# A change to a kernel

A Trainium2 kernel in raw Bass. Each change is traced through the code before it is run; then its result is given, and at the end why.

## The inputs

From the reference program:

~~~python
D_MODEL = 2048
BATCH = 1
SEQ = 128
DEPTH = 1
DEC_BATCH = 1
DEC_SEQ = 128
PAST_LEN = 128
GRID_W = 64
GLA_W = D_MODEL // 2
CONV_W = D_MODEL - GLA_W
GLA_HEADS = 4
DV_HEAD = GLA_W // GLA_HEADS
DK_HEAD = DV_HEAD // 2
GLA_DK = GLA_HEADS * DK_HEAD
GATE_RANK = 16
GATE_TAU = 16.0
CHUNK = 64
CONV_K = 31
N_EXPERTS = 16
N_GROUPS = 4
EXPERTS_PER_GROUP = N_EXPERTS // N_GROUPS
TOP_K = 2
MOE_FF = D_MODEL // 2
EXPERT_BLOCK = 128
DEEPNORM_ALPHA = (2 * DEPTH) ** 0.25
DEEPNORM_BETA = (8 * DEPTH) ** -0.25
EPS = 1e-5
V_START = 2 * GLA_DK
V_END = V_START + GLA_W
SPLIT_POINTS = (GLA_DK, 2 * GLA_DK, V_END, V_END + GLA_W, V_END + GLA_W + GATE_RANK, V_END + GLA_W + 2 * GATE_RANK)
IN_COLS = SPLIT_POINTS[-1] + 2 * CONV_W
kernel_name = 'hybrid_gla_conformer_moe_diffusion_step'
~~~

The reference program's inputs, by name, type and shape:

~~~text
x_prompt: float32 [1, 128, 2048]
x_sample: float32 [1, 128, 2048]
state_gla: float32 [1, 1, 2, 4, 128, 256]
c: float32 [1, 2048]
c_ctx: float32 [2048]
w_mod: float32 [1, 2048, 12288]
b_mod: float32 [1, 12288]
w_in: float32 [1, 2048, 5152]
w_gate_up: float32 [1, 2, 16, 512]
b_gate: float32 [1, 2, 512]
gla_norm_g: float32 [1, 1024]
w_dw: float32 [1, 31, 1024]
b_dw: float32 [1, 1024]
conv_ln_g: float32 [1, 1024]
conv_ln_b: float32 [1, 1024]
w_out: float32 [1, 2048, 2048]
ln1_g: float32 [1, 2048]
ln1_b: float32 [1, 2048]
ln2_g: float32 [1, 2048]
ln2_b: float32 [1, 2048]
w_router: float32 [2048, 16]
b_router: float32 [16]
w_e_gate: float32 [1, 16, 2048, 1024]
w_e_up: float32 [1, 16, 2048, 1024]
w_e_down: float32 [1, 16, 1024, 2048]
~~~

## The kernel

This version passes the check below. Parts that the changes do not touch are left out, as marked.

~~~python
from contextlib import ExitStack
import concourse.bass as bass
from concourse import mybir
ALU = mybir.AluOpType
ACT = mybir.ActivationFunctionType
F32 = mybir.dt.float32
I32 = mybir.dt.int32
U32 = mybir.dt.uint32
AX = mybir.AxisListType
P = 128
G = 2
D = 2048
KT = D // P
BANK = 512
NQ = D // BANK
HEADS, DK, DV = 4, 128, 256
# ... lines 17 to 30 left out
SLOTS = 8
DEEP = 12
UNIT = 2048
SEG_UNITS = KT
PASS_UNITS = 8
PASSES_IN = 5
PASS_COL = (4128, 3104, 0, 1024, 2048)
# ... lines 38 to 47 stand in the diff
C_SUM = C_SEL + 8 * P
# ... lines 49 to 53 left out
def hybrid_step(nc, x_prompt, x_sample, state_gla, c, c_ctx, w_mod, b_mod, w_in, w_gate_up, b_gate,
# ... lines 55 to 57 left out
    with ExitStack() as ctx:
# ... lines 59 to 61 left out
        def sem(name):
            return ctx.enter_context(nc.semaphore(name))
        ps = [ctx.enter_context(nc.psum_tensor(f"bank{i}", [P, BANK], F32)) for i in range(8)]
        ring = sb("ring", [P, SLOTS, UNIT])
        xres = sb("xres", [P, G, D])
        hT = sb("hT", [P, KT, G * P])
        arena = sb("arena", [P, 5 * 2048])
        work = sb("work", [P, 10720])
# ... lines 70 to 78 left out
        rt = sb("rt", [P, 14, 32])
        extra = sb("extra", [P, 4, NE * MAX_EXTRA])
        steps = sb("steps", [P, 5, NSTEP + 1], I32)
        def part(t, at, *dims):
            n = 1
            for d in dims:
                n *= d
            v = t[:, at:at + n]
            if len(dims) == 2:
                return v.rearrange("p (a b) -> p a b", a=dims[0])
            if len(dims) == 3:
                return v.rearrange("p (a b c) -> p a b c", a=dims[0], b=dims[1])
            return v
        modrow = part(late, 0, 4, BANK)
        lnrow = part(late, UNIT, 2, BANK)
        condT = part(late, UNIT + 1024, KT, 32)
# ... lines 95 to 105 left out
        wgu = part(arena, 5120, 2, BANK)
# ... lines 107 to 109 left out
        h2 = part(arena, 0, G, D)
        g2b = part(arena, 4096, G, D)
        g1b = part(arena, 4096, G, D)
        yf = part(arena, 8192, D)
        kTt = part(work, 0, 2, HEADS, P)
        kdec = part(work, 1024, 2, BANK)
        attnT = part(work, 2048, 2, HEADS, P)
        qTt = part(work, 3072, 2, HEADS, P)
        smid = part(work, 4096, 2, HEADS, DV)
        sig = part(work, 4096, G, 1024)
        s0 = part(work, 6144, 2, HEADS, DV)
# ... lines 121 to 127 stand in the diff
        XT = part(work, 0, KT, CAP)
        hs = part(work, 2048, 2, BANK)
        hh = part(work, 3072, 2, BANK)
        lng = part(work, 4096, D)
        lnb = part(work, 6144, D)
        junk = part(work, 8192, BANK)
        hT8 = part(work, 8192, FT, P)
        hTs = part(work, 8192, 4, 2 * ONE)
        places = part(work, 9216, 4 * P)
        place3 = part(work, 10560, P)
        hTs3 = part(work, 8704, 4, 2 * ONE)
# ... lines 139 to 147 left out
        before = const[:, C_BEFORE:C_BEFORE + P]
# ... lines 149 to 158 left out
        slot = [sem(f"slot{i}") for i in range(DEEP)]
        used = sem("weights_used")
        s_zero = sem("zeroed")
        s_const, s_rows, s_tap, s_wz, s_wgu, s_s0, s_wr, s_bmod, s_ln, s_lnb, s_ln2 = [
            sem(n) for n in ("const_in", "rows_in", "taps_in", "wz_in", "wgu_in", "s0_in", "router_in",
                             "bmod_in", "ln1_in", "ln1_bcast_in", "ln2_bcast_in")]
        s_sum = sem("sum_columns_in")
        s_cond, s_ident, cond_ps = [sem(n) for n in ("cond_in", "ident_in", "cond_ps")]
        s_x = [sem("x_prompt_in"), sem("x_sample_in")]
        silu_c = sem("cond_silu")
        rows_ps, tap_ps, cond_rdy, tap_rdy, xpos = [sem(n) for n in (
            "rows_ps", "tap_ps", "cond_ready", "tap_ready", "pos_added")]
        xT_ps, xT_ev, part_ev, col_ps, bcol_rdy, col_rdy, h_dve, h_act = [sem(n) for n in (
# ... lines 172 to 177 stand in the diff
        uT_ps, uT_ev, conv_c, back_ps, back_var, back_sd, back_ev = [sem(n) for n in (
            "uT_ps", "uT_evacuated", "conv_chain", "conv_back_ps", "conv_var", "conv_sd", "conv_normed")]
        a_ps, a_exp, a_rdy, at_ps, at_ev, kv_ps, kv_ev, kv2_ps, o_ps, o_sq, o_rdy = [sem(n) for n in (
            "decays_ps", "decays_exp", "qk_decayed", "attn_ps", "attn_masked", "kv_ps", "state_mid", "kv2_ps",
            "o_ps", "o_rms", "o_ready")]
        fin_rdy, state_out = sem("final_state_ready"), sem("state_out")
        yT_ps, yT_ev, cT_ps, cT_ev = [sem(n) for n in ("yT_ps", "yT_evacuated", "cT_ps", "cT_evacuated")]
        g1_in, mod2_in, row2, g1_row, mod2_row = [sem(n) for n in (
            "g1_broadcast", "ln1_mod_broadcast", "ln1_mod_rows", "g1_rows_kept", "ln1_mod_rows_kept")]
        m_ev, half_out, ln_v, ln_s, xn_rdy, h2_rdy, h2T_ps, h2T_v, h2T_s, lg_ps = [sem(n) for n in (
            "m_evacuated", "out_proj_prompt", "ln1_var", "ln1_sd", "x_normed", "h2_ready", "h2T_ps", "h2T_dve", "h2T_act", "logits_ps")]
        lmax, lexp, sel_rdy, rk_ps, tab_rdy = [sem(n) for n in (
            "logit_max", "logit_exp", "selected", "rank_ps", "steps_ready")]
        dch, ach = sem("dve_chain"), sem("act_chain")
        st_sel, st_gath, st_wTp, st_wN, st_xv, st_cmb, st_add = [sem(n) for n in (
            "step_selected", "step_gather_ps", "step_wT_ps", "step_wT", "step_x", "step_combine_ps", "step_added")]
        bk_a, bk_v, bk_hTp, bk_hT, bk_y = [sem(n) for n in (
            "block_gate", "block_up", "block_hT_ps", "block_hT", "block_y")]
        places_rdy, g2_row, g2_in = [sem(n) for n in ("places_ready", "g2_rows_kept", "g2_broadcast")]
        x1_rdy, added, t_var, t_sd, out_s = [sem(n) for n in (
            "x1_ready", "all_steps_added", "tail_var", "tail_sd", "out_done")]
        t_out = [sem("y_prompt_ready"), sem("y_sample_ready")]
        pch = sem("pool_chain")
        wmod2, win2, wout2 = w_mod[0], w_in[0], w_out[0]
# ... lines 202 to 208 stand in the diff
            eng.wait_ge(tab_rdy, 1)
# ... lines 210 to 222 left out
        block = ctx.enter_context(nc.Block())
# ... lines 224 to 238 stand in the diff
                        unit(ring[:, n % SLOTS, :].rearrange("p (i n) -> p i n", i=4),
                             wmod2[u * 512:(u + 1) * 512, s * D + qb * BANK:s * D + (qb + 1) * BANK]
                             .rearrange("(i p) n -> p i n", i=4))
            def wide_pass(w, col, us=range(PASS_UNITS), seg=None, kt0=0):
                for i, u in enumerate(us):
                    unit(ring[:, n % SLOTS, :].rearrange("p (i n) -> p i n", i=2),
# ... lines 245 to 248 left out
            for qb in range(1, NQ):
# ... lines 250 to 258 left out
            def expert(t, e, first=False):
                for i in range(STEP_UNITS):
                    sl = i % DEEP
                    r = i // 2
                    if i < 16:
                        w = w_e_gate if i % 2 == 0 else w_e_up
                        src = w[0, e, r * 256:(r + 1) * 256, :].rearrange("(i p) n -> p i n", i=2)
                        dst = buffer(sl).rearrange("p (i n) -> p i n", i=2)
                    else:
# ... lines 268 to 280 stand in the diff
            sp.wait_ge(tab_rdy, 2)
            with sp.Fori(0, MAX_EXTRA) as j:
                go = sp.value_load(steps[0:1, 3, bass.ds(j + NE, 1)], min_val=0, max_val=1)
                eo = sp.value_load(steps[0:1, 0, bass.ds(j + NE, 1)], min_val=0, max_val=NE - 1)
                with sp.If(go > 0):
# ... lines 286 to 292 stand in the diff
                for d in range(2):
# ... lines 294 to 305 stand in the diff
            pool.wait_ge(tab_rdy, 2)
            for g in range(G):
                nc.gpsimd.tensor_tensor(xres[:, g, :], xres[:, g, :], lng, ALU.mult).then_inc(pch, 1)
            for g in range(G):
                pool.wait_ge(pch, g + 1)
                nc.gpsimd.tensor_tensor(xres[:, g, :], xres[:, g, :], lnb, ALU.add).then_inc(x1_rdy, 1)
# ... lines 312 to 315 left out
        def _(act):
            n = 0
            def link(ins):
                nonlocal n
                n += 1
                ins.then_inc(ach, 1)
                act.wait_ge(ach, n)
# ... lines 323 to 332 left out
            act.dma_start(rows[56:88, :], r128(b_mod[0, 0:2 * D])).then_inc(s_rows, 16)
# ... lines 334 to 337 left out
            for kt in range(KT):
                q, j = divmod(kt, NQ)
                act.wait_ge(col_rdy, q + 1)
                nc.scalar.activation(hT[:, kt, P:2 * P], hT[:, kt, P:2 * P], ACT.Identity,
                                     bias=modcol[:, 0, q, j, 1:2], scale=modcol[:, 1, q, j, 1:2]).then_inc(h_act, 1)
            act.dma_start(wz, win2[:, Z_COL:Z_COL + 32].rearrange("(k p) n -> p k n", p=P)).then_inc(s_wz, 16)
            act.dma_start(const[:, P:C_SEL], table[:, P:C_SEL]).then_inc(s_const, 16)
# ... lines 345 to 351 stand in the diff
            for i, w in enumerate((ln1_g, ln1_b)):
                for g in range(G):
                    act.dma_start(lnrow[g:97 + g:32, i, :], w[0].rearrange("(q j) -> q j", q=NQ)).then_inc(s_ln, 16)
            for d in range(2):
                act.dma_start(wgu[RANK * d:RANK * d + RANK, d, :], w_gate_up[0, d]).then_inc(s_wgu, 16)
            act.dma_start(wgu[2 * RANK:2 * RANK + 1, :, :], b_gate).then_inc(s_wgu, 16)
            def evac(p, dst, func):
                act.wait_ge(used, pass_end(p))
                for g in range(G):
                    for hf in range(2):
                        nc.scalar.activation(dst[:, g, hf * BANK:(hf + 1) * BANK],
# ... lines 363 to 369 left out
            def gates(g, banks):
                if g == 0:
                    act.wait_ge(gate_rdy, 2)
                for d in range(2):
                    dst = gg[:, g, d, :]
                    act.wait_ge(gate_ps, 2 * (1 - g) + d + 1)
                    nc.scalar.activation(grelu[:, d, :], ps[banks[d]][:, :], ACT.Relu, scale=-1.0).then_inc(gate_out, 1)
                    link(nc.scalar.activation(dst, ps[banks[d]][:, :], ACT.Abs))
                    link(nc.scalar.activation(dst, dst, ACT.Exp, scale=-1.0))
# ... lines 379 to 396 stand in the diff
                for g in range(G):
                    act.dma_start(scratch[place, g].rearrange("(q j) -> q j", q=NQ),
                                  modrow[g:97 + g:32, place, :]).then_inc(signal, 16)
# ... lines 400 to 413 stand in the diff
                                         ACT.Exp).then_inc(a_exp, 1)
# ... lines 415 to 467 left out
            for g in range(G):
                for q in range(NQ):
                    act.dma_start(g2q[32 * q:32 * q + 32, g, :],
                                  scratch[3, g, q * BANK:(q + 1) * BANK].partition_broadcast(32)).then_inc(g2_in, 16)
            act.wait_ge(x1_rdy, 2)
# ... lines 473 to 481 stand in the diff
                act.wait_ge(bk_hTp, t * 3 + 1)
# ... lines 483 to 517 left out
        def _(pe):
            n = 0
            mm = nc.tensor.matmul
            tr = nc.tensor.transpose
            def arrive():
                pe.wait_ge(slot[n % SLOTS], 16 * (n // SLOTS + 1))
# ... lines 524 to 526 left out
            def seg_units(bank, kts):
                nonlocal n
                for kt in kts:
                    arrive()
                    for q in range(NQ):
                        last = mm(ps[bank][seg_slice(q), :], condT[:, kt, :],
# ... lines 533 to 538 stand in the diff
                    if qb:
                        pe.wait_ge(part_ev, 2 * qb - 1 + s)
                    elif s:
                        x_transposed(0)
                    for u in range(4):
                        arrive()
                        for i in range(4):
                            last = mm(ps[4 + s][seg_slice(i), :], condT[:, 4 * u + i, :],
                                      ring[:, n % SLOTS, i * BANK:(i + 1) * BANK], start=(u == 0), stop=(u == 3))
                        last.then_inc(used, 1)
                        n += 1
            def x_transposed(g):
# ... lines 551 to 554 left out
                for b in range(4):
                    if g:
                        pe.wait_ge(xT_ev, b + 1)
                    for i in range(4):
                        kt = 4 * b + i
# ... lines 560 to 571 left out
            def wide_pass(bank, us=range(PASS_UNITS), before=None, after=None):
                nonlocal n
                for u in us:
                    arrive()
                    for i in range(2):
                        kt = 2 * u + i
# ... lines 578 to 584 left out
                    last.then_inc(used, 1)
# ... lines 586 to 612 left out
            pe.wait_ge(col_rdy, NQ)
# ... lines 614 to 616 left out
            def gates(g, banks):
                for d in range(2):
                    mm(ps[banks[d]][:, :], zT[:, g * P:(g + 1) * P], wgu[:, d, :], start=True, stop=True).then_inc(gate_ps, 1)
# ... lines 620 to 629 left out
            for p in range(1, PASSES_IN):
                def free_bank(k):
# ... lines 632 to 639 left out
                    if p == 3 and k == 0:
# ... lines 641 to 655 stand in the diff
                        pe.wait_ge(s_wgu, 48)
# ... lines 657 to 664 stand in the diff
                        else:
                            pe.wait_ge(back_ev, 1)
                        for cc in range(CC):
                            last = tr(ps[BACK_BANKS[g][cc // 4]][:, (cc % 4) * P:(cc % 4 + 1) * P], convacc[:, cc, g, :], ident)
# ... lines 669 to 673 left out
            def segment_part(k):
                seg_units(0, range((0, 3, 6, 9, 12)[k], (3, 6, 9, 12, 16)[k]))
            def decays(gi, g):
# ... lines 677 to 683 stand in the diff
                for d in range(2):
                    for h in range(HEADS):
                        last = mm(ps[2 + d][:, h * P:(h + 1) * P], gg[:, g, d, h * P:(h + 1) * P], incl[d],
                                  start=True, stop=True)
                    last.then_inc(a_ps, 1)
                for d in range(2):
                    mm(ps[4 + d][:, :], rest[d], gg[:, g, d, :], start=True, stop=True).then_inc(a_ps, 1)
                for i in range(2):
                    for h in range(HEADS):
                        last = tr(ps[6 + i][:, h * P:(h + 1) * P], qk[:, g, i * 512 + h * P:i * 512 + (h + 1) * P], ident)
                    last.then_inc(a_ps, 1)
# ... lines 695 to 710 left out
            def outputs(gi, g):
# ... lines 712 to 715 left out
                for h in range(HEADS):
# ... lines 717 to 723 left out
                    for i, (d, ch, st) in enumerate(parts):
                        r = slice(HALF * ch, HALF * ch + HALF)
                        last = mm(o[r, :], qTt[:, d, h, r], st[:, d, h, :], start=False,
# ... lines 727 to 729 left out
            def conv_transposed(i):
# ... lines 731 to 733 left out
                for k in range(4):
# ... lines 735 to 742 stand in the diff
            segment_part(1)
# ... lines 744 to 749 left out
            decays(1, 0)
# ... lines 751 to 757 left out
            for i in range(G * 8):
                g, kt = divmod(i, 8)
# ... lines 760 to 764 left out
            def h2_transposed(g):
                pe.wait_ge(h2_rdy, g + 1)
                for b in range(4):
                    if g:
                        pe.wait_ge((h2T_v, h2T_s)[b % 2], b // 2 + 1)
                    for i in range(4):
                        kt = 4 * b + i
# ... lines 772 to 782 left out
            for g in range(G):
                for u in range(PASS_UNITS):
                    at = (n + u) % SLOTS
                    pe.wait_ge(slot[at], 16 * ((n + u) // SLOTS + 1))
                    for i in range(2):
                        kt = 2 * u + i
# ... lines 789 to 794 left out
                    if g == 1:
                        last.then_inc(used, 1)
# ... lines 797 to 814 left out
            def unit_in(t, i):
                sl = i % DEEP
                pe.wait_ge(slot[sl], t * 32 + 16 * ((PRE_UNITS // SLOTS if sl < SLOTS else 0) + i // DEEP + 1))
# ... lines 818 to 824 left out
            def up(t, *parts, rest=False):
                pe.wait_ge(st_xv, t * 4 + 4)
                for i in range(16):
# ... lines 828 to 841 left out
                    for c0, rows, place in parts:
                        for k in range(2):
                            kt = 2 * (i // 2) + k
# ... lines 845 to 849 left out
                    last.then_inc(used, 1)
                pe.wait_ge(st_sel, t + 2)
            def down(t, *parts):
                pe.wait_ge(bk_hT, t * 2 + 2)
                for i in range(FT):
# ... lines 855 to 861 left out
                    last.then_inc(used, 1)
# ... lines 863 to 871 left out
            def one(t):
# ... lines 873 to 877 left out
                for j in range(G * NQ):
# ... lines 879 to 886 left out
                    mm(ps[j][:, :], wselT[r, g, :], yf[r, g * BANK:(g + 1) * BANK], start=True, stop=True).then_inc(st_cmb, 1)
# ... lines 888 to 903 left out
            def three(t):
# ... lines 905 to 917 left out
                for j in range(G * NQ):
# ... lines 919 to 922 left out
                    mm(ps[j][:, :], wselT3[r, g, :], yf[r, 2 * BANK:3 * BANK], start=False, stop=True).then_inc(st_cmb, 1)
            def four(t):
# ... lines 925 to 936 left out
                for j in range(G * NQ):
                    g, q = divmod(j, NQ)
                    mm(ps[j][:, :], wselT[:, g, :], yf[:, q * BANK:(q + 1) * BANK], start=True, stop=True).then_inc(st_cmb, 1)
# ... lines 940 to 947 left out
        def _(dve):
            n = 0
            v = nc.vector
            def link(ins):
                nonlocal n
                n += 1
                ins.then_inc(dch, 1)
                dve.wait_ge(dch, n)
            link(v.memset(small[:, 63:64], EPS))
            dve.wait_ge(s_zero, 1)
# ... lines 958 to 960 left out
            def part_out(qb, s):
                dve.wait_ge(used, (10 * qb - 2 if qb else 0) + 4 * (s + 1))
# ... lines 963 to 967 left out
            def x_out(g):
                if g:
                    dve.wait_ge(s_x[1], 32)
                    v.tensor_tensor(xres[:, 1, :], xres[:, 1, :], posb, ALU.add).then_inc(xpos, 1)
# ... lines 972 to 982 left out
            v.tensor_scalar(bcol[:, 1], ps[6][:, 72:88].rearrange("p (a c) -> p a c", a=NQ),
                            1.0, None, ALU.add).then_inc(bcol_rdy, 1)
            dve.wait_ge(bcol_rdy, 1)
            dve.wait_ge(xT_ev, 8)
            for qb in range(NQ):
# ... lines 988 to 990 left out
                v.tensor_tensor(modcol[:, :, qb], ps[6][:, 0:16].rearrange("p (s j c) -> p s j c", s=2, j=NQ),
                                bcol[:, :, qb].unsqueeze(3).broadcast_to([P, 2, NQ, G]), ALU.add).then_inc(col_rdy, 1)
                dve.wait_ge(col_rdy, qb + 1)
                for j in range(NQ):
# ... lines 995 to 1000 stand in the diff
            dve.wait_ge(xpos, 1)
            for i in range(4):
                g, hf = divmod(i, 2)
# ... lines 1004 to 1009 stand in the diff
                v.tensor_copy(uT[:, 4 * (i % 2):4 * (i % 2) + 4, g, PAD:PAD + P],
                              ps[U_BANKS[i]][:, :].rearrange("p (c t) -> p c t", c=4)).then_inc(uT_ev, 1)
            dve.wait_ge(uT_ev, 4)
            done = 0
            for c0 in range(0, CC, 2):
                for k in range(TAPS):
                    for cc in (c0, c0 + 1):
                        src = uT[:, cc, :, k:k + P]
                        if k == 0:
                            last = v.tensor_scalar(convacc[:, cc], src, tapT[:, cc, 0:1], tapT[:, cc, TAPS:TAPS + 1],
                                                   ALU.mult, ALU.add)
                        else:
                            dve.wait_ge(conv_c, done - 1)
                            last = v.scalar_tensor_tensor(convacc[:, cc], src, tapT[:, cc, k:k + 1], convacc[:, cc],
# ... lines 1024 to 1029 stand in the diff
                    link(v.bn_stats(stats[:, g, b, :], ps[BACK_BANKS[g][b]][:, :]))
                v.bn_aggr(small[:, 50 + 2 * g:52 + 2 * g], stats[:, g, 0:2, :]).then_inc(back_var, 1)
                dve.wait_ge(back_sd, g + 1)
                link(v.reciprocal(small[:, 34 + g:35 + g], small[:, 32 + g:33 + g]))
                for b in range(2):
                    last = v.tensor_scalar(cn[:, g, b * BANK:(b + 1) * BANK], ps[BACK_BANKS[g][b]][:, :],
# ... lines 1036 to 1038 left out
            def gla(gi, g):
                for d in range(2):
# ... lines 1041 to 1048 left out
                    dve.wait_ge(a_ps, 6 * gi + 6)
                    v.tensor_tensor(kTt[:, d], ps[7][:, :].rearrange("p (h t) -> p h t", h=HEADS), kTt[:, d],
# ... lines 1051 to 1056 stand in the diff
                                      ps[2 + d][:, :].rearrange("p (h t) -> p h t", h=HEADS)).then_inc(at_ev, 1)
                if g == 1:
                    dve.wait_ge(s_s0, 16)
                    dve.wait_ge(cT_ps, 4)
                    for i in range(8):
                        d, h = divmod(i, HEADS)
                        dve.wait_ge(kv_ps, i // 2 + 1)
                        v.scalar_tensor_tensor(smid[:, d, h, :], s0[:, d, h, :], decay[:, d, d, h:h + 1],
                                               ps[4 + i // 2][:, (i % 2) * DV:(i % 2 + 1) * DV],
                                               ALU.mult, ALU.add).then_inc(kv_ev, 1)
                else:
                    dve.wait_ge(kv_ev, 12)
                    for i in range(8):
                        d, h = divmod(i, HEADS)
                        dve.wait_ge(kv2_ps, i // 2 + 1)
                        v.scalar_tensor_tensor(s0[:, d, h, :], smid[:, d, h, :], decay[:, d, 1 - d, h:h + 1],
                                               ps[4 + i // 2][:, (i % 2) * DV:(i % 2 + 1) * DV],
                                               ALU.mult, ALU.add).then_inc(fin_rdy, 1)
# ... lines 1075 to 1080 left out
            def segment_in(s, bank, units):
                dve.wait_ge(used, units)
                v.tensor_tensor(modrow[:, s - 2, :], ps[bank][:, :], modrow[:, s - 2, :], ALU.add).then_inc(seg_dve, 1)
            dve.wait_ge(ev[4], 4)
            gla(0, 1)
            dve.wait_ge(s_bmod, 32)
            segment_in(4, 0, pass_end(4) + 1 + SEG_UNITS)
            gla(1, 0)
            for i in range(4):
                g, b = divmod(i, 2)
                dve.wait_ge(yT_ps, i + 1)
                v.tensor_tensor(hT[:, 4 * b:4 * b + 4, g * P:(g + 1) * P],
                                ps[2 + i][:, :].rearrange("p (k t) -> p k t", k=4),
# ... lines 1094 to 1100 stand in the diff
            dve.wait_ge(g1_in, 32)
            def evacuate(p, g):
                nonlocal n
                for hf in range(2):
# ... lines 1105 to 1108 left out
                    dve.wait_ge(m_ev, 4 * p + 2 * g + hf + 1)
# ... lines 1110 to 1123 stand in the diff
                dve.wait_ge(ln_s, g + 1)
# ... lines 1125 to 1129 left out
                v.scalar_tensor_tensor(h2[:, g, :], h2[:, g, :], small[:, 42 + g:43 + g], B2b[:, g, :],
                                       ALU.mult, ALU.add).then_inc(h2_rdy, 1)
# ... lines 1132 to 1144 left out
            v.tensor_scalar(places[:, 3 * P:4 * P], iota, float(CAP), None, ALU.add).then_inc(places_rdy, 1)
# ... lines 1146 to 1209 left out
            v.tensor_scalar(steps[:, 1, 0:NE], rt[:, 10, 0:NE], 1.0, None, ALU.add).then_inc(tab_rdy, 1)
# ... lines 1211 to 1239 left out
            def add(t):
                for j in range(8):
# ... lines 1242 to 1244 left out
                    v.tensor_tensor(xres[:, g, cs], ps[j][:, :], xres[:, g, cs], ALU.add).then_inc(st_add, 1)
            gained = [hs[:, 0, :], hs[:, 1, :], hh[:, 0, :], hh[:, 1, :]]
            def gain_add(t):
                dve.wait_ge(pch, 2 * G)
                dve.wait_ge(g2_in, 16 * (G + G * NQ))
                for j in range(9):
# ... lines 1251 to 1255 left out
                    if j:
                        g, q = divmod(j - 1, 4)
                        cs = slice(q * BANK, (q + 1) * BANK)
                        dve.wait_ge(st_add, t * 8 + (8 + j))
# ... lines 1260 to 1266 stand in the diff
                dve.wait_ge(bk_a, t * 3 + 3)
                v.tensor_tensor(hTs, hs[:, 1, 0:256].rearrange("p (c s) -> p c s", c=4),
# ... lines 1269 to 1275 stand in the diff
                add(t)
            def two(t):
# ... lines 1278 to 1280 left out
                gathered(t + 1, 0)
# ... lines 1282 to 1288 stand in the diff
                e = dve.value_load(steps[0:1, 0, bass.ds(t, 1)], min_val=0, max_val=NE - 1)
                weigh(wsel3, e, place3).then_inc(bk_v, 1)
                dve.wait_ge(st_wTp, t + 1)
                v.tensor_copy(wselT3, ps[4][:, 256:512].rearrange("p (g t) -> p g t", g=G))
# ... lines 1293 to 1299 stand in the diff
                v.tensor_copy(hT8[:, 0:4, :], ps[0][:, :].rearrange("p (c s) -> p c s", c=4)).then_inc(bk_hT, 1)
                dve.wait_ge(bk_hTp, t * 3 + 3)
                dve.wait_ge(bk_a, t * 3 + 3)
# ... lines 1303 to 1309 stand in the diff
                weights_next(t)
# ... lines 1311 to 1314 left out
                for hf in range(2):
                    dve.wait_ge(bk_hTp, t * 3 + 2 * hf + 1)
# ... lines 1317 to 1323 stand in the diff
            dve.wait_ge(places_rdy, 1)
            dve.wait_ge(tab_rdy, 1)
# ... lines 1326 to 1332 stand in the diff
            v.memset(small[:, 62:63], 0.0).then_inc(added, 1)
            dve.wait_ge(added, 1)
            for g in range(G):
                for q in range(NQ):
# ... lines 1337 to 1339 left out
            for g in range(G):
                dve.wait_ge(t_sd, g + 1)
                link(v.reciprocal(small[:, 42 + g:43 + g], small[:, 40 + g:41 + g]))
                for hf in range(2):
# ... lines 1344 to 1346 left out
                    v.scalar_tensor_tensor(xres[:, g, cs], xres[:, g, cs], small[:, 42 + g:43 + g], lnb[:, cs],
                                           ALU.mult, ALU.add).then_inc(t_out[g], 1)
# ... lines 1349 to 1381 left out
def kernel(**inputs):
# ... lines 1383 to 1389 left out
    for name, a in [(n, inputs[n]) for n in _INS] + [("table", table), ("pos", pos)]:
        a = _np.ascontiguousarray(a)
        arrays[f"in_{name}_dram"] = a
        args.append(nc.dram_tensor(f"in_{name}_dram", a.shape, _mybir.dt.from_np(a.dtype), kind="ExternalInput").ap())
    for i, (shape, dtype) in enumerate(_OUTS):
        dt = _mybir.dt.from_np(_np.dtype(dtype))
        args.append(nc.dram_tensor(f"out_{i}_dram", shape, dt, kind="ExternalOutput").ap())
# ... lines 1397 to 1399 left out
~~~

## The check

Each version is built for the chip and then run in the instruction-level simulator with its race detector on. The run must end, and the outputs must be finite and agree with the reference within bounds. A version can fail by a data race, a semaphore race, a deadlock, NaN or inf, wrong values, a read of memory that it has not written, or a refusal by the build. The simulator fills memory that was never written with NaN and refuses most reads of bytes that still belong to an earlier tile.

## Change 1, to the kernel above

~~~diff
--- before.py
+++ after.py
@@ -38,10 +38,12 @@
 Z_COL = 3072
 GATE_BANKS = {1: (1, 2), 0: (2, 3)}
 U_BANKS = (5, 6, 0, 5)
-BACK_BANKS = ((6, 0), (1, 6))
+BACK_BANKS = ((6, 0), (1, 0))
+SUM_BANK = 4
 H2T_BANKS = (0, 1, 2, 5)
 STEP_UNITS = 24
 PRE_UNITS = 6 * SEG_UNITS + (PASSES_IN + 2) * PASS_UNITS
+PE_UNITS = PRE_UNITS - SEG_UNITS
 MAX_EXTRA = G * P * 2 // (CAP + 1)
 NSTEP = NE + MAX_EXTRA
 C_ID, C_INCF, C_RESTF, C_INCB, C_RESTB, C_BEFORE, C_ONES, C_IOTA, C_SEL = [P * i for i in range(9)]
@@ -121,7 +123,8 @@
         UW = P + 2 * PAD
         uT = part(work, 8192, CC, G, UW)
         modpart = part(work, 0, 2, BANK)
-        grelu = part(work, 0, 2, BANK)
+        grelu = part(arena, 4096, 2, BANK)
+        segacc = part(work, 0, G, D)
         segrow = part(work, 3072, BANK)
         G2b = part(work, 0, G, D)
         B2b = part(work, 4096, G, D)
@@ -172,6 +175,7 @@
             "xT_ps", "xT_evacuated", "modpart_evacuated", "modcol_ps", "bcol_ready", "modcol_ready",
             "h1_prompt", "h1_sample")]
         seg_out, seg_add, seg_dve = [sem(n) for n in ("seg_out", "seg_added", "seg_evacuated")]
+        g1_acc, g1_ps, g1_add, col_one = [sem(n) for n in ("g1_products", "g1_sum_ps", "g1_added", "one_columns")]
         z_ps, z_ev, gate_ps, gate_out, gate_rdy = [sem(n) for n in (
             "z_ps", "z_evacuated", "gate_ps", "gate_out", "gate_ready")]
         ev = [sem(f"pass{i}_evacuated") for i in range(PASSES_IN)]
@@ -202,7 +206,7 @@
         def pass_bank(p, i):
             return (4 * p + i) % 7
         def pass_end(p):
-            return 2 * SEG_UNITS + PASS_UNITS + 2 * PASS_UNITS * p - (1 if p else 0)
+            return 2 * SEG_UNITS + PASS_UNITS * (1 + p) + max(0, PASS_UNITS * (p - 2) - 1)
         def seg_slice(q):
             return slice(32 * q, 32 * q + 32)
         def for_steps(eng, one, two, three, four):
@@ -224,15 +228,20 @@
         @block.sync
         def _(sp):
             n = 0
-            def unit(dst, src):
+            by_pe, by_dve = [], []
+            def unit(dst, src, dve_unit=False):
                 nonlocal n
                 if n >= SLOTS:
-                    sp.wait_ge(used, n - SLOTS + 1)
+                    if n - SLOTS in by_dve:
+                        sp.wait_ge(g1_acc, G * (by_dve.index(n - SLOTS) + 1))
+                    else:
+                        sp.wait_ge(used, by_pe.index(n - SLOTS) + 1)
+                (by_dve if dve_unit else by_pe).append(n)
                 sp.dma_start(dst, src).then_inc(slot[n % SLOTS], 16)
                 n += 1
             def segment(s, kts=range(KT)):
                 for kt in kts:
-                    unit(ring[:, n % SLOTS, :], wmod2[kt * P:(kt + 1) * P, s * D:(s + 1) * D])
+                    unit(ring[:, n % SLOTS, :], wmod2[kt * P:(kt + 1) * P, s * D:(s + 1) * D], s == 2)
             def first_mod(qb):
                 for s in range(2):
                     for u in range(4):
@@ -268,13 +277,13 @@
                         src = w_e_down[0, e, (i - 16) * P:(i - 15) * P, :]
                         dst = buffer(sl)
                     if first and i < SLOTS:
-                        sp.wait_ge(used, PRE_UNITS + i - SLOTS + 1)
+                        sp.wait_ge(used, PE_UNITS + i - SLOTS + 1)
                     elif first and i == SLOTS:
                         sp.wait_ge(lg_ps, 2)
                     elif first and i == SLOTS + 2:
                         sp.wait_ge(g2_row, 32)
                     elif not first or i >= DEEP:
-                        sp.wait_ge(used, t * STEP_UNITS + (PRE_UNITS + i - DEEP + 1))
+                        sp.wait_ge(used, t * STEP_UNITS + (PE_UNITS + i - DEEP + 1))
                     sp.dma_start(dst, src).then_inc(slot[sl], 16)
             for t in range(NE):
                 expert(t, t % NGRP * PER + t // NGRP, t == 0)
@@ -286,7 +295,7 @@
                     expert(j + NE, eo)
         @block.gpsimd
         def _(pool):
-            for t in (condT[:, :, :], modrow[:, :, :], lnrow[:, :, :], wgu, attnT, uT):
+            for t in (condT[:, :, :], modrow[:, :, :], lnrow[:, :, :], wgu, uT):
                 nc.gpsimd.memset(t, 0.0).then_inc(s_zero, 1)
             nc.gpsimd.memset(zT, 1.0).then_inc(s_zero, 1)
             def gates(g):
@@ -294,12 +303,13 @@
                     pool.wait_ge(gate_out, 4 * (1 - g) + 2 * d + 2)
                     nc.gpsimd.tensor_tensor(gg[:, g, d, :], gg[:, g, d, :], grelu[:, d, :], ALU.add).then_inc(gate_rdy, 1)
             def add_segment(s):
-                pool.wait_ge(seg_out, s - 1)
+                pool.wait_ge(seg_out, 1)
                 nc.gpsimd.tensor_tensor(modrow[:, s - 2, :], modrow[:, s - 2, :], segrow, ALU.add).then_inc(seg_add, 1)
             gates(1)
             pool.wait_ge(s_bmod, 32)
-            add_segment(2)
             gates(0)
+            pool.wait_ge(g1_ps, 1)
+            nc.gpsimd.memset(attnT, 0.0).then_inc(s_zero, 1)
             add_segment(3)
             pool.wait_ge(xn_rdy, 2)
             pool.wait_ge(s_lnb, 32)
@@ -345,7 +355,7 @@
             act.dma_start(const[:, C_SUM + 2:C_END], table[:, C_SUM + 2:C_END]).then_inc(s_const, 16)
             act.dma_start(taprow[0:TAPS, :], w_dw[0]).then_inc(s_tap, 16)
             act.dma_start(taprow[TAPS:TAPS + 1, :], b_dw).then_inc(s_tap, 16)
-            act.wait_ge(s_zero, 7)
+            act.wait_ge(s_zero, 6)
             mod_rows = b_mod[0].rearrange("(s q j) -> q s j", q=NQ, j=BANK)
             for g in range(G):
                 act.dma_start(modrow[g:97 + g:32, :, :], mod_rows[:, 2:6, :]).then_inc(s_bmod, 16)
@@ -379,18 +389,16 @@
                     nc.scalar.activation(dst, dst, ACT.Ln, bias=ones[:, 0:1]).then_inc(gate_out, 1)
             def segment_out(s):
                 act.wait_ge(used, pass_end(2 * s - 2) + 1)
-                if s == 3:
-                    act.wait_ge(seg_add, 1)
                 nc.scalar.copy(segrow, ps[7][:, :]).then_inc(seg_out, 1)
             gates(1, GATE_BANKS[1])
             evac(2, qk, ACT.Copy)
-            segment_out(2)
             gates(0, GATE_BANKS[0])
             evac(3, vv, ACT.Copy)
             for g in range(G):
                 act.wait_ge(back_var, g + 1)
                 nc.scalar.activation(small[:, 32 + g:33 + g], small[:, 51 + 2 * g:52 + 2 * g], ACT.Sqrt,
                                      bias=small[:, 63:64]).then_inc(back_sd, 1)
+            act.wait_ge(gate_rdy, 4)
             evac(4, rs, ACT.Silu)
             segment_out(3)
             def keep(place, signal):
@@ -400,14 +408,14 @@
             def broadcast(dst, place, signal):
                 for g in range(G):
                     act.dma_start(dst[:, g, :], scratch[place, g].partition_broadcast(P)).then_inc(signal, 16)
-            act.wait_ge(seg_add, 1)
+            act.wait_ge(g1_add, 1)
             keep(0, g1_row)
             for gi, g in enumerate((1, 0)):
                 if gi:
                     act.wait_ge(o_ps, 2)
                 else:
                     act.wait_ge(gate_rdy, 4)
-                    act.wait_ge(seg_add, 2)
+                    act.wait_ge(seg_add, 1)
                 for d in range(2):
                     act.wait_ge(a_ps, 6 * gi + 1 + d)
                     nc.scalar.activation(qTt[:, d], ps[2 + d][:, :].rearrange("p (h t) -> p h t", h=HEADS),
@@ -473,9 +481,9 @@
             act.dma_start(lng, ln2_g[0].partition_broadcast(P)).then_inc(s_ln2, 16)
             act.dma_start(lnb, ln2_b[0].partition_broadcast(P)).then_inc(s_ln2, 16)
             def up_done(t):
-                act.wait_ge(used, t * STEP_UNITS + (PRE_UNITS + 16))
+                act.wait_ge(used, t * STEP_UNITS + (PE_UNITS + 16))
             def down_done(t):
-                act.wait_ge(used, t * STEP_UNITS + (PRE_UNITS + 24))
+                act.wait_ge(used, t * STEP_UNITS + (PE_UNITS + 24))
             def one(t):
                 up_done(t)
                 nc.scalar.copy(hs[:, 0, :], ps[0][:, :]).then_inc(bk_a, 1)
@@ -533,6 +541,9 @@
                                   ring[:, n % SLOTS, q * BANK:(q + 1) * BANK], start=(kt == 0), stop=(kt == KT - 1))
                     last.then_inc(used, 1)
                     n += 1
+            def skip_unit():
+                nonlocal n
+                n += 1
             def first_mod(qb):
                 nonlocal n
                 for s in range(2):
@@ -641,15 +652,26 @@
                         pe.wait_ge(uT_ev, 4)
                     if p == 4 and k == 0:
                         pe.wait_ge(gate_out, 8)
+                    if p == 4 and k == 2:
+                        pe.wait_ge(g1_add, 1)
                     if k == 3:
                         pe.wait_ge(ev[p - 1], 1)
                 def after(u):
                     s = 2 + (p - 1) // 2
-                    if u == 0 and p == 1:
+                    if u == 0 and p == 3:
                         pe.wait_ge(tap_rdy, 2)
-                    if u == 0 and p == 3:
-                        pe.wait_ge(seg_out, 1)
-                    seg_units(7, [8 * ((p - 1) % 2) + u])
+                    if p >= 3:
+                        seg_units(7, [8 * (p - 3) + u])
+                    else:
+                        skip_unit()
+                    if p == 3 and u == 4:
+                        pe.wait_ge(g1_acc, G * SEG_UNITS)
+                        pe.wait_ge(col_one, 1)
+                        for g in range(G):
+                            for q in range(NQ):
+                                last = mm(ps[SUM_BANK][seg_slice(q), :], rt[:, g, :], segacc[:, g, q * BANK:(q + 1) * BANK],
+                                          start=(g == 0), stop=(g == 1))
+                        last.then_inc(g1_ps, 1)
                     if p == 1 and u == 2:
                         pe.wait_ge(ev[0], 4)
                         pe.wait_ge(z_ev, 1)
@@ -657,8 +679,8 @@
                         gates(1, GATE_BANKS[1])
                     if p == 2 and u == 1:
                         u_transposed()
-                    if p == 4 and u in (1, 4):
-                        g = (u - 1) // 3
+                    if p == 4 and u in (4, 7):
+                        g = (u - 4) // 3
                         if g == 0:
                             pe.wait_ge(ev[3], 4)
                             pe.wait_ge(conv_c, TAPS * CC)
@@ -677,7 +699,7 @@
                 if gi == 0:
                     pe.wait_ge(gate_rdy, 4)
                     pe.wait_ge(ev[4], 4)
-                    pe.wait_ge(seg_out, 2)
+                    pe.wait_ge(seg_out, 1)
                 else:
                     pe.wait_ge(o_rdy, 4)
                     pe.wait_ge(kv_ev, 8)
@@ -735,8 +757,8 @@
                     cc = 4 * (i % 2) + k
                     last = tr(ps[1][:, k * P:(k + 1) * P], cn[:, g, cc * P:(cc + 1) * P], ident)
                 last.then_inc(cT_ps, 1)
+            decays(0, 1)
             pe.wait_ge(back_ev, 2)
-            decays(0, 1)
             conv_transposed(0)
             segment_part(0)
             conv_transposed(1)
@@ -995,6 +1017,26 @@
                     kt = NQ * qb + j
                     v.tensor_scalar(hT[:, kt, 0:P], hT[:, kt, 0:P], modcol[:, 1, qb, j, 0:1], modcol[:, 0, qb, j, 0:1],
                                     ALU.mult, ALU.add).then_inc(h_dve, 1)
+            link(v.memset(rt[:, 0:2, :], 0.0))
+            link(v.memset(rt[:, 0, 0:1], 1.0))
+            v.memset(rt[:, 1, 1:2], 1.0).then_inc(col_one, 1)
+            made = 0
+            def seg_product(kt):
+                nonlocal made
+                unit = 2 * SEG_UNITS + PASS_UNITS + 2 * kt + 1
+                dve.wait_ge(slot[unit % SLOTS], 16 * (unit // SLOTS + 1))
+                w = ring[:, unit % SLOTS, :]
+                for g in range(G):
+                    if kt == 0:
+                        last = v.tensor_scalar(segacc[:, g, :], w, condT[:, kt, g:g + 1], None, ALU.mult)
+                    else:
+                        dve.wait_ge(g1_acc, made - 1)
+                        last = v.scalar_tensor_tensor(segacc[:, g, :], w, condT[:, kt, g:g + 1], segacc[:, g, :],
+                                                      ALU.mult, ALU.add)
+                    last.then_inc(g1_acc, 1)
+                    made += 1
+            for kt in range(8):
+                seg_product(kt)
             dve.wait_ge(tap_ps, 1)
             v.tensor_copy(tapT[:, :, :], ps[7][:, 0:256].rearrange("p (c k) -> p c k", c=CC)).then_inc(tap_rdy, 1)
             dve.wait_ge(used, pass_end(1))
@@ -1004,6 +1046,8 @@
                 dve.wait_ge(ev[0], i + 1)
                 cs = slice(hf * BANK, (hf + 1) * BANK)
                 v.tensor_tensor(uu[:, g, cs], ps[pass_bank(1, i)][:, :], sig[:, g, cs], ALU.mult).then_inc(ev[1], 1)
+            seg_product(8)
+            seg_product(9)
             for i in range(4):
                 g = i // 2
                 dve.wait_ge(uT_ps, i + 1)
@@ -1024,6 +1068,12 @@
                                                           ALU.mult, ALU.add)
                         last.then_inc(conv_c, 1)
                         done += 1
+                        if done % 6 == 0 and done <= 36:
+                            seg_product(9 + done // 6)
+                        if done == 180:
+                            dve.wait_ge(s_bmod, 32)
+                            dve.wait_ge(g1_ps, 1)
+                            v.tensor_tensor(modrow[:, 0, :], ps[SUM_BANK][:, :], modrow[:, 0, :], ALU.add).then_inc(g1_add, 1)
             for g in range(G):
                 dve.wait_ge(back_ps, g + 1)
                 for b in range(2):
@@ -1051,6 +1101,7 @@
                                     ALU.mult).then_inc(a_rdy, 1)
                     dve.wait_ge(a_exp, 6 * gi + 3 * d + 3)
                     v.tensor_tensor(kdec[:, d, :], qk[:, g, 512:1024], kdec[:, d, :], ALU.mult).then_inc(a_rdy, 2)
+                dve.wait_ge(s_zero, 7)
                 for d in range(2):
                     dve.wait_ge(at_ps, 2 * gi + d + 1)
                     v.copy_predicated(attnT[:, d], incl[d].bitcast(U32).unsqueeze(1).broadcast_to([P, HEADS, P]),
@@ -1094,7 +1145,7 @@
                                 gcol[:, 0, 4 * b:4 * b + 4].unsqueeze(2).broadcast_to([P, 4, P]), ALU.mult).then_inc(yT_ev, 1)
             dve.wait_ge(s_ln, 64)
             dve.wait_ge(seg_dve, 1)
-            dve.wait_ge(seg_add, 2)
+            dve.wait_ge(seg_add, 1)
             link(v.scalar_tensor_tensor(lnrow[:, 1, :], modrow[:, 2, :], 1.0, lnrow[:, 1, :], ALU.add, ALU.mult))
             link(v.scalar_tensor_tensor(modrow[:, 2, :], modrow[:, 2, :], 1.0, lnrow[:, 0, :], ALU.add, ALU.mult))
             v.tensor_tensor(modrow[:, 1, :], modrow[:, 1, :], lnrow[:, 1, :], ALU.add).then_inc(row2, 1)
@@ -1110,14 +1161,14 @@
                     link(v.scalar_tensor_tensor(xres[:, g, cs], xres[:, g, cs], ALPHA, g1b[:, g, cs], ALU.mult, ALU.add))
                     v.bn_stats(stats[:, g, q, :], xres[:, g, cs]).then_inc(dch, 1)
                     n += 1
-            dve.wait_ge(used, PRE_UNITS - SEG_UNITS - PASS_UNITS)
+            dve.wait_ge(used, PE_UNITS - SEG_UNITS - PASS_UNITS)
             evacuate(0, 0)
             evacuate(0, 1)
             for g in range(G):
                 if g == 0:
                     dve.wait_ge(half_out, 1)
                 else:
-                    dve.wait_ge(used, PRE_UNITS - SEG_UNITS)
+                    dve.wait_ge(used, PE_UNITS - SEG_UNITS)
                 evacuate(1, g)
                 dve.wait_ge(dch, n)
                 v.bn_aggr(small[:, 36 + 2 * g:38 + 2 * g], stats[:, g, :, :]).then_inc(ln_v, 1)
@@ -1260,7 +1311,7 @@
                         v.tensor_tensor(xres[:, g, cs], gained[(j - 1) % 4], xres[:, g, cs], ALU.add)
             def one(t):
                 weights_next(t)
-                dve.wait_ge(used, t * STEP_UNITS + (PRE_UNITS + 16))
+                dve.wait_ge(used, t * STEP_UNITS + (PE_UNITS + 16))
                 v.tensor_copy(hh[:, 0, :], ps[1][:, :]).then_inc(bk_v, 3)
                 gathered(t + 1, 0)
                 dve.wait_ge(bk_hTp, t * 3 + 3)
@@ -1269,7 +1320,7 @@
                                 ps[3][:, 0:256].rearrange("p (c s) -> p c s", c=4), ALU.mult).then_inc(bk_hT, 2)
                 gathered(t + 1, 1)
                 dve.wait_ge(g2_in, 16 * (G + G * NQ))
-                dve.wait_ge(used, t * STEP_UNITS + (PRE_UNITS + 24))
+                dve.wait_ge(used, t * STEP_UNITS + (PE_UNITS + 24))
                 for g in range(G):
                     v.tensor_tensor(yf[:, g * BANK:(g + 1) * BANK], ps[3][:, :], g2q[:, g, :], ALU.mult).then_inc(bk_y, 2)
                 dve.wait_ge(pch, 2 * G)
@@ -1282,7 +1333,7 @@
                 dve.wait_ge(bk_hTp, t * 3 + 3)
                 v.tensor_copy(hT8[:, 0:4, :], ps[2][:, :].rearrange("p (c s) -> p c s", c=4)).then_inc(bk_hT, 2)
                 gathered(t + 1, 1)
-                dve.wait_ge(used, t * STEP_UNITS + (PRE_UNITS + 24))
+                dve.wait_ge(used, t * STEP_UNITS + (PE_UNITS + 24))
                 v.tensor_copy(yf[:, BANK:2 * BANK], ps[3][:, :]).then_inc(bk_y, 2)
                 gain_add(t)
             def three(t):
@@ -1293,7 +1344,7 @@
                 weights_next(t)
                 dve.wait_ge(bk_a, t * 3 + 1)
                 v.tensor_tensor(hh[:, 0, :], hs[:, 0, :], ps[1][:, :], ALU.mult).then_inc(bk_v, 1)
-                dve.wait_ge(used, t * STEP_UNITS + (PRE_UNITS + 16))
+                dve.wait_ge(used, t * STEP_UNITS + (PE_UNITS + 16))
                 v.tensor_copy(hh[:, 1, :], ps[3][:, :]).then_inc(bk_v, 1)
                 gathered(t + 1, 0)
                 dve.wait_ge(bk_hTp, t * 3 + 1)
@@ -1303,7 +1354,7 @@
                 v.tensor_tensor(hTs3, hs[:, 1, 0:256].rearrange("p (c s) -> p c s", c=4),
                                 ps[3][:, 0:256].rearrange("p (c s) -> p c s", c=4), ALU.mult).then_inc(bk_hT, 1)
                 gathered(t + 1, 1)
-                dve.wait_ge(used, t * STEP_UNITS + (PRE_UNITS + 24))
+                dve.wait_ge(used, t * STEP_UNITS + (PE_UNITS + 24))
                 v.tensor_copy(yf[:, BANK:2 * BANK], ps[1][:, :]).then_inc(bk_y, 2)
                 gain_add(t)
             def four(t):
@@ -1317,7 +1368,7 @@
                     v.tensor_copy(hT8[:, 4 * hf:4 * hf + 4, :],
                                   ps[hf][:, :].rearrange("p (c s) -> p c s", c=4)).then_inc(bk_hT, 1)
                 gathered(t + 1, 1)
-                dve.wait_ge(used, t * STEP_UNITS + (PRE_UNITS + 24))
+                dve.wait_ge(used, t * STEP_UNITS + (PE_UNITS + 24))
                 for q in range(2, 4):
                     v.tensor_copy(yf[:, q * BANK:(q + 1) * BANK], ps[2 + q][:, :]).then_inc(bk_y, 1)
                 gain_add(t)
@@ -1326,7 +1377,7 @@
             select_next(0)
             gathered(0, 0)
             gathered(0, 1)
-            segment_in(5, 3, PRE_UNITS)
+            segment_in(5, 3, PE_UNITS)
             v.memset(small[:, 62:63], 0.0).then_inc(st_add, 8)
             extra_steps()
             for_steps(dve, one, two, three, four)
~~~

### Trace

1. Hunks in order.
- BACK_BANKS (1,6)→(1,0); new SUM_BANK=4; PE_UNITS=136 beside PRE_UNITS=152.
- grelu moves to arena 4096..5120; segacc takes work 0..4096.
- New semaphores g1_acc, g1_ps, g1_add, col_one; new pass_end.
- Sync keeps by_pe/by_dve lists; segment 2 units go to DVE.
- Pool: attnT memset moves behind g1_ps; add_segment(2) is gone.
- Act: s_zero 6; segment_out(2) is gone; gate_rdy 4 before evac(4); g1_add before keep(0); seg_add 1.
- PE: skip_unit, bank 7 segments only in p≥3, sum matmuls at p=3 u=4, back transposes at u 4/7, decays(0,1) before back_ev 2.
- DVE: rt columns, seg_product, modrow[0] addition, s_zero 7, and used waits on PE_UNITS.

2. Counts on `used`. First mods plus pass 0 give 32+8=40. Passes 1 and 2 have 8 PE units each: 48, 56. Pass 3 alternates wide and segment, so its last wide unit is 56+15=71; pass 4 is 72+15=87. The new pass_end gives 40, 48, 56, 71, 87. Segment 3 ends at 88, segment 4 at 104, the output passes at 112 and 120, segment 5 at 136. PE_UNITS=136, and the waits at PE_UNITS-24=112 and PE_UNITS-16=120 match. Expert slot waits keep PRE_UNITS//SLOTS=19, since all 152 DMAs still occur. The counts agree.

3. Ring ownership. DVE unit = 41+2kt: 41 for kt=0, 57 for kt=8, 71 for kt=15. Unit 41 waits on slot[1] ≥ 96; its DMA waited for unit 33 through `used` 34. Unit 49 waits for unit 41 through g1_acc 2; unit 71 waits for unit 63 (kt 11) through g1_acc 24; unit 73 waits for unit 65 (kt 12) through 26. Each release follows both products of that kt. PE skips one index at each of these units, so its later slot waits stay aligned. The next DMA increment on an odd slot comes only after the DVE that waited has incremented g1_acc; no two DMAs compete for one wait value.

4. Does Sync, PE or DVE lock up? DVE does kt 0..7 before tapT and uu. Unit 55 needs unit 47 (kt 3) and preceding PE units of pass 1; pass 1 no longer waits for tap_rdy. Pass 2 k=3 waits ev[1] ≥ 1, which DVE gives after kt 7. Products 8 and 9 need units 57 and 59, whose predecessors are already consumed. Products 10..15 come at done 6..36; unit 71 follows unit 70, which needs unit 62, pass 2 u=3. That follows the u transposes, for which DVE has already evacuated. PE at p=3 u=4 waits g1_acc 32, reached at done 36. DVE at done 180 waits g1_ps, given by that block. PE p=4 k=2 waits g1_add, from done 180. No cycle appears.

5. Back path. At p=4 u=4 PE waits ev[3] 4 and conv_c 248, then banks 6 and 0. Act gives back_sd 1 before evac(4), DVE gives back_ev 1, and u=7 uses banks 1 and 0 after it. Act then gets back_var 2 and reaches evac(4). The new gate_rdy 4 depends on Pool gates(0), which precede Pool's g1_ps wait. Decays(0,1) now uses banks 2..7; bank 6 was released by back_ev 1, and banks 0/1 are touched only after back_ev 2. Bank 7 waits seg_out 1, now the only segment_out. This closes.

6. Arithmetic. segacc[:,g,:] is the sum over kt of weights times condT[p,kt,g]. rt[:,0,0] and rt[:,1,1] are ones and the other 31 columns zero, so the matmuls with g=0 start and g=1 stop put group g in row 32q+g and zero in the other rows. Each q is its own quadrant, so the starts do not clear another group's bits, as the Trainium skill's PSUM page says for separate quadrants. The accumulator dependency waits made-1: at kt=1 g=0, made=2, wait 1; g=1 waits 2; the last, made=31, waits 30. Right value for each half. Operands are fp32 SBUF with a [P,1] scalar, legal on DVE. The memsets of rt are linked, and col_one follows.

7. segacc aliases modpart, kTt, kdec, attnT, qTt and segrow. modpart's PE reads precede the col_rdy work. Sum matmuls read segacc before g1_ps; Pool's attnT memset waits g1_ps, and DVE waits s_zero 7 before copy_predicated. Act writes segrow after `used` 88, after the sum in PE order; the skill says matmuls complete in program order. qTt waits seg_add 1. Six early memsets match Act's wait of 6. Other tenants of those columns are in printed declarations, and some of arena 4096..5120 are in omitted ones. The gate_rdy wait before rs fits a known alias with grelu.

8. Bank 7: tap transposes stay until DVE's copy; the first segment 3 matmul at p=3 u=0 waits tap_rdy 2. modrow[0]: DVE waits s_bmod 32 and g1_ps, Act waits g1_add before storing. Good.

9. Bank 4: is it free at p=3 u=4? Pass 2 puts i=3 there, and Act's evac(2) reads it. The printed pass 3 wait is `pe.wait_ge(ev[p-1], 1)`, only i=0. g1_acc has no dependency on evac(2). Old bank 4 reuse at p=4 was covered by gate_out 8. PE's gates(0) writes banks 2 and 3 after pass 2, so it needs a wait on ev[2]; its call and wait are in omitted lines. Gates(1) uses `ev[0], 4`; a like wait placed before u=4 closes this, while a later call would leave Act's read unordered. The printed lines do not settle it; Act's order, gates(0) ahead of evac(3), is consistent with an early call.

10. Weighing: counts, slot ownership, deadlock paths, back banks and the sum close on printed lines. The riskiest new access is the sum matmul into bank 4, whose order against evac(2) rests on the unprinted gates(0) wait. A data race there is the main alternative; no printed line proves it. A pass is forecast.

Verdict before the run: it passes the check (chance of passing: 70 in 100).

### Result

The version passed the check.

## Why change 1 passed

A near version failed with a data race:

~~~text
RaceCondition: Single-core race (core 0)
WRITE(work) without proper synchronization with prior op WRITE(work) which is Pool instruction #9, but this WRITE is only synchronized with Pool instructions through #5.
Prior Instruction I-1292 :  PL Memset out=[dt.float32@work_set+2048:[[10720, 128], [1, 1024]]] mode=Const constant=0  update:S[zeroed]++1
[cut]
~~~

From that version to this one:

~~~diff
--- before.py
+++ after.py
@@ -296,5 +296,5 @@
         @block.gpsimd
         def _(pool):
-            for t in (condT[:, :, :], modrow[:, :, :], lnrow[:, :, :], wgu, attnT, uT):
+            for t in (condT[:, :, :], modrow[:, :, :], lnrow[:, :, :], wgu, uT):
                 nc.gpsimd.memset(t, 0.0).then_inc(s_zero, 1)
             nc.gpsimd.memset(zT, 1.0).then_inc(s_zero, 1)
@@ -356,5 +356,5 @@
             act.dma_start(taprow[0:TAPS, :], w_dw[0]).then_inc(s_tap, 16)
             act.dma_start(taprow[TAPS:TAPS + 1, :], b_dw).then_inc(s_tap, 16)
-            act.wait_ge(s_zero, 7)
+            act.wait_ge(s_zero, 6)
             mod_rows = b_mod[0].rearrange("(s q j) -> q s j", q=NQ, j=BANK)
             for g in range(G):
@@ -482,7 +482,7 @@
             act.dma_start(lnb, ln2_b[0].partition_broadcast(P)).then_inc(s_ln2, 16)
             def up_done(t):
-                act.wait_ge(used, t * STEP_UNITS + (PRE_UNITS + 16))
+                act.wait_ge(used, t * STEP_UNITS + (PE_UNITS + 16))
             def down_done(t):
-                act.wait_ge(used, t * STEP_UNITS + (PRE_UNITS + 24))
+                act.wait_ge(used, t * STEP_UNITS + (PE_UNITS + 24))
             def one(t):
                 up_done(t)
@@ -1102,5 +1102,5 @@
                     dve.wait_ge(a_exp, 6 * gi + 3 * d + 3)
                     v.tensor_tensor(kdec[:, d, :], qk[:, g, 512:1024], kdec[:, d, :], ALU.mult).then_inc(a_rdy, 2)
-                dve.wait_ge(s_zero, 8)
+                dve.wait_ge(s_zero, 7)
                 for d in range(2):
                     dve.wait_ge(at_ps, 2 * gi + d + 1)
@@ -1345,5 +1345,5 @@
                 dve.wait_ge(bk_a, t * 3 + 1)
                 v.tensor_tensor(hh[:, 0, :], hs[:, 0, :], ps[1][:, :], ALU.mult).then_inc(bk_v, 1)
-                dve.wait_ge(used, t * STEP_UNITS + (PRE_UNITS + 16))
+                dve.wait_ge(used, t * STEP_UNITS + (PE_UNITS + 16))
                 v.tensor_copy(hh[:, 1, :], ps[3][:, :]).then_inc(bk_v, 1)
                 gathered(t + 1, 0)
@@ -1355,5 +1355,5 @@
                                 ps[3][:, 0:256].rearrange("p (c s) -> p c s", c=4), ALU.mult).then_inc(bk_hT, 1)
                 gathered(t + 1, 1)
-                dve.wait_ge(used, t * STEP_UNITS + (PRE_UNITS + 24))
+                dve.wait_ge(used, t * STEP_UNITS + (PE_UNITS + 24))
                 v.tensor_copy(yf[:, BANK:2 * BANK], ps[1][:, :]).then_inc(bk_y, 2)
                 gain_add(t)
~~~

The easiest place to break is `segacc = part(work, 0, G, D)`. It covers work 0 to 4096, and `attnT` lies at 2048 to 3072, inside its g=1 half. The passing version clears `attnT` once, after `pool.wait_ge(g1_ps, 1)`. PE raises `g1_ps` on its last sum matmul, behind `pe.wait_ge(g1_acc, G * SEG_UNITS)`, so all 32 products are written and `segacc` has been read. DVE then waits `s_zero` 7 before `copy_predicated`.

The near version also kept `attnT` in Pool's opening list. Its message names a Pool memset of 1024 elements at work+2048. If Pool #5 is the first memset, `condT`, then #9 is the fifth, `attnT`. "Through #5" then matches DVE's `dve.wait_ge(s_zero, 1)`. The second write is likely the first `segacc[:, 1, :]` product; the message cuts its name. Removing `attnT` from the list takes away that unordered write and lowers the counts to 6 and 7.

The deciding rule comes from the message: a write must be synchronized with another engine's earlier write to the same bytes. The near version's leftover `PRE_UNITS` waits ask `used` for 16 units too many and would likely hang; the run shown reports only the race.

On a chip. No chip run of this version is shown, and a pass in the simulator leaves that open.

The trace in hindsight. The forecast was right. Step 7 decided it: the aliases of `segacc`, the memset behind `g1_ps`, and six early memsets for Act's wait of 6. It did not single out the early-list clear as the danger. Recounted: `pass_end` gives 40, 48, 56, 71, 87; `PE_UNITS` is 152-16=136; DVE units run 41 to 71; 2*16=32 products; pass 2's last bank is (8+3)%7=4.

Step 9 left bank 4 against `evac(2)` open on unprinted lines, and step 7 rested on unprinted tenants of arena and a guessed alias for `gate_rdy`. The clean run settles these for the simulator only.

To carry over. When a new accumulator takes over bytes of a buffer that another engine clears at the start, check that the clear moves behind the accumulator's last read, that the early clear is gone or is waited for before the accumulator's first write, and that every wait on the clearing semaphore is recounted.
